# A change to a kernel

A Trainium2 kernel in Tile for eight cores. Each change is traced through the code before it is run; then its result is given, and at the end why.

## The inputs

From the reference program:

~~~python
D_MODEL = 1024
BATCH = 1
SEQ = 512
DEPTH = 2
CTX_LEN = 256
GRID_W = 64
HEAD_DIM = 64
FOURIER_W = 256
FOURIER_GROUPS = 4
ATTN_HEADS = 6
ATTN_KV_HEADS = 2
ATTN_GROUP = ATTN_HEADS // ATTN_KV_HEADS
ATTN_W = ATTN_HEADS * HEAD_DIM
KV_W = ATTN_KV_HEADS * HEAD_DIM
RWKV_HEADS = 6
RWKV_W = RWKV_HEADS * HEAD_DIM
MIX_W = FOURIER_W + ATTN_W + RWKV_W
WINDOW = 128
BLOCK = 128
ROPE_BASE = 10000.0
DECAY_LORA = 64
ICLR_LORA = 64
GATE_LORA = 128
CONV_W = 3
FFN_DIM = 2752
N_MOD = 9
NORM_EPS = 1e-6
GN_EPS = 64e-5
IN_WIDTHS = (FOURIER_W, ATTN_W, KV_W, KV_W, RWKV_W, RWKV_W, RWKV_W, DECAY_LORA, DECAY_LORA, ICLR_LORA, ICLR_LORA, GATE_LORA)
IN_W = FOURIER_W + ATTN_W + 2 * KV_W + 3 * RWKV_W + 2 * DECAY_LORA + 2 * ICLR_LORA + GATE_LORA
kernel_name = 'hybrid_fourier_swa_rwkv7_prefix_dit'
_drawn_inputs = setup_float32
def setup_float32(seed: int = 0) -> dict:
    key = jax.random.key(0)
    ks = jax.random.split(key, 32)
    L, D, F = DEPTH, D_MODEL, FFN_DIM
    f32 = jnp.float32
    def nrm(i, shape, scale):
        return jax.random.normal(ks[i], shape, f32) * scale
    return {
        'x': nrm(0, (BATCH, SEQ, D), 1.0),
        'c': nrm(1, (BATCH, D), 1.0),
        'ctx': nrm(2, (BATCH, CTX_LEN, D), 1.0),
        'c_ctx': nrm(3, (D,), 1.0),
        'mod_w': nrm(4, (L, D, N_MOD * D), 0.5 * D ** -0.5),
        'mod_b': nrm(5, (L, N_MOD * D), 0.02),
        'norm_g': 1.0 + nrm(6, (L, 6, D), 0.05),
        'ffn1_wi': nrm(7, (L, D, 2 * F), D ** -0.5),
        'ffn1_wo': nrm(8, (L, F, D), F ** -0.5),
        'mix_w_in': nrm(9, (L, D, IN_W), D ** -0.5),
        'mix_w_out': nrm(10, (L, MIX_W, D), MIX_W ** -0.5),
        'attn_sink': nrm(11, (L, ATTN_HEADS), 0.5),
        'rwkv_conv': nrm(12, (L, CONV_W, 3 * RWKV_W), 0.2).at[:, CONV_W // 2].add(1.0),
        'rwkv_w0': jax.random.uniform(ks[13], (L, 2, RWKV_W), f32, -6.0, 1.0),
        'rwkv_w2': nrm(14, (L, 2, DECAY_LORA, RWKV_W), 0.1),
        'rwkv_a0': nrm(15, (L, 2, RWKV_W), 0.5),
        'rwkv_a2': nrm(16, (L, 2, ICLR_LORA, RWKV_W), 0.5 * ICLR_LORA ** -0.5),
        'rwkv_g2': nrm(17, (L, GATE_LORA, RWKV_W), GATE_LORA ** -0.5),
        'rwkv_k_k': 0.85 + nrm(18, (L, RWKV_W), 0.05),
        'rwkv_k_a': 1.0 + nrm(19, (L, RWKV_W), 0.05),
        'rwkv_r_k': nrm(20, (L, RWKV_HEADS, HEAD_DIM), 0.1),
        'rwkv_ln_g': 1.0 + nrm(21, (L, RWKV_W), 0.05),
        'rwkv_ln_b': nrm(22, (L, RWKV_W), 0.02),
        'ffn2_wi': nrm(23, (L, D, 2 * F), D ** -0.5),
        'ffn2_wo': nrm(24, (L, F, D), F ** -0.5),
    }
def setup_float32(seed=0):
    import zlib
    import numpy as np
    out = dict(_drawn_inputs(seed))
    spreads = {}
    factors = {'attn_sink': 64.0,
     'rwkv_w2': 4.426,
     'rwkv_k_k': 15.117,
     'rwkv_k_a': 3.852,
     'rwkv_ln_g': 13.609,
     'rwkv_ln_b': 33.991}
    for name, (base, spread) in spreads.items():
        noise = np.random.default_rng([zlib.crc32(name.encode()), seed]).standard_normal(out[name].shape)
        drawn = base * np.exp(spread * noise) if base else spread * noise
        out[name] = jnp.asarray(drawn.astype(out[name].dtype))
    for name, factor in factors.items():
        out[name] = (out[name] * factor).astype(out[name].dtype)
    return out
def setup_inputs():
    return {k: jnp.asarray(v).astype(jnp.bfloat16) for k, v in setup_float32(0).items()}
~~~

## The kernel

This version passes the check below. Parts that the changes do not touch are left out, as marked.

~~~python
import numpy as np
import ml_dtypes
import concourse.bass as bass
from concourse import mybir
from concourse.kernels.custom_comms import mesh
F32 = mybir.dt.float32
BF = mybir.dt.bfloat16
ALU = mybir.AluOpType
ACT = mybir.ActivationFunctionType
AX = mybir.AxisListType
G8 = [list(range(8))]
AXES = ("core_a", "core_b", "hbm")
# ... lines 13 to 18 left out
O_F, O_Q, O_K, O_V, O_R, O_LW, O_LA, O_G = 0, 256, 640, 768, 896, 2048, 2176, 2304
# ... lines 20 to 31 left out
def _consts():
# ... lines 33 to 36 left out
    same = blk[:, None] == blk[None, :]
    lt = s[:, None] < s[None, :]
    le = s[:, None] <= s[None, :]
    st = [same & lt, same & lt.T]
# ... lines 41 to 54 left out
    i2 = np.concatenate([np.eye(64), np.eye(64)], 0).astype(np.float32)
# ... lines 56 to 66 left out
    rope = np.zeros((8, 128, 2, 2, 96), np.float32)
# ... lines 68 to 83 left out
        for R in range(8):
# ... lines 85 to 92 left out
        for R in range(8):
# ... lines 94 to 117 left out
PER_CORE = ("rope", "amask", "dft", "oh")
# ... lines 119 to 122 left out
class _Kern:
    def __init__(self, tc, ins, outs):
        self.tc, self.nc, self.ins, self.outs = tc, tc.nc, ins, outs
        self.flip = 0
    def ps(self, shape, dt=F32, tag="ps"):
        return self.psum.tile(shape, dt, name=tag, tag=tag, bufs={"ps": 5, "at": 2, "atp": 1}[tag])
    def after(self, dma, inst):
        if inst is not None:
            self.tc.add_manual_dep(dma.ins, inst.ins.name, mybir.DependencyInfo(mybir.DependencyClass.Sync, mybir.DependencyReason.DATA), reason="pace")
        return dma
    def load(self, out, in_):
        d = self.nc.sync.dma_start(out=out, in_=in_)
        self.after(d, self.gate)
        return d
    def feed(self, inst, n=1):
        self.gate = inst
# ... lines 139 to 144 left out
        mesh.tile_mesh_alltoall_device(self.tc, out, in_, replica_groups=G8, stream=stream)
    def copy(self, out, in_):
        self.flip ^= 1
        if self.flip:
            self.nc.scalar.copy(out, in_)
        else:
            self.nc.vector.tensor_copy(out, in_)
    def acopy(self, out, in_):
        self.nc.scalar.copy(out, in_)
    def vcopy(self, out, in_):
        self.nc.vector.tensor_copy(out, in_)
    def tt(self, out, a, b, op, eng=None):
        (eng or self.nc.vector).tensor_tensor(out=out, in0=a, in1=b, op=op)
    def stt(self, out, a, s, b, op0, op1):
        self.nc.vector.scalar_tensor_tensor(out=out, in0=a, scalar=s, in1=b, op0=op0, op1=op1)
    def mm(self, out, lhsT, rhs, start=True, stop=True):
        return self.nc.tensor.matmul(out, lhsT, rhs, start=start, stop=stop)
# ... lines 162 to 164 left out
        nc.scalar.activation(tmp, x, ACT.Exp, scale=-1.0)
        nc.scalar.activation(tmp, tmp, ACT.Ln, bias=self.b_one[0:n])
        nc.scalar.activation(out, tmp, ACT.Exp, scale=-1.0)
    def run(self):
        tc, nc, ins = self.tc, self.nc, self.ins
        self.gate = None
# ... lines 171 to 173 left out
        with tc.sbuf_pool(name="cst", bufs=1) as cst, tc.sbuf_pool(name="wts", bufs=2) as wts, \
# ... lines 175 to 178 left out
            with tc.sbuf_pool(name="ffnA", bufs=1, reuse_waits="tile") as p:
                self.rounds([self.ffn_in(0, 0, c, p) for c in range(3)])
                rest = self.ffn(0, 0, p, [], lambda c: self.chain(self.ffn_post(0, 0, c), self.mix_in(0, c)))
                self.drain(rest)
            self.mixer(0)
            with tc.sbuf_pool(name="ffnB", bufs=1, reuse_waits="tile") as p:
# ... lines 185 to 187 left out
                self.drain(rest)
            self.mixer(1)
            with tc.sbuf_pool(name="ffnC", bufs=1, reuse_waits="tile") as p:
                self.rounds([self.chain(self.mix_post(1, c), self.ffn_in(1, 1, c, p)) for c in range(2)])
                rest = self.ffn(1, 1, p, [], lambda c: self.chain(self.ffn_post(1, 1, c), self.final(c, p)))
                self.drain(rest)
# ... lines 194 to 198 left out
    def step(g):
        if g is not None:
            next(g, None)
    @staticmethod
    def drain(gens):
        for g in gens:
            for _ in g:
                pass
    @staticmethod
    def rounds(gens):
        live = list(gens)
# ... lines 210 to 218 left out
    def setup(self):
        tc, nc, ins, cst = self.tc, self.nc, self.ins, self.cst
# ... lines 221 to 224 left out
        C = {}
# ... lines 226 to 241 left out
        def ld(k):
# ... lines 243 to 246 left out
            src = h[bass.ds(pid, 1)].squeeze(0) if k in PER_CORE else h[:]
            self.load(t[:], src)
            C[k] = t
        self.C = C
        ld("ident")
        self.ident = C["ident"]
# ... lines 253 to 262 left out
        e0 = cst.tile([128, 96], BF, name="e0")
        nc.vector.memset(e0[:], 0.0)
        nc.vector.memset(e0[0:1, :], 1.0)
        self.e0 = e0
        self.RhT = cst.tile([128, 12, 96], BF, name="RhT")
        nc.gpsimd.memset(self.RhT[:], 0.0)
        self.xs = [cst.tile([128, 8, 32], F32, name="x%d" % c) for c in range(3)]
        pt = self.ps([128, 8, 96], BF)
        for k in range(8):
            nc.tensor.transpose(pt[:, k, :], xt[:, k * 128:(k + 1) * 128], self.ident[0:96, 0:96])
        for c in range(3):
            self.copy(self.xs[c][:], pt[:, :, 32 * c:32 * c + 32])
        pr = self.ps([128, 2, 128], BF)
        for i in range(2):
            nc.tensor.transpose(pr[:, i, :], rows[:, i, :], self.ident[:])
        rT = cst.tile([128, 2, 128], F32, name="rT")
# ... lines 279 to 283 left out
        th = cst.tile([128, 16], F32, name="cth")
        self.sigmoid(th[:], cT, th[:])
        scT = self.scT = cst.tile([128, 8, 2], BF, name="scT")
        self.tt(scT[:].rearrange("p k c -> p c k"), th[:].rearrange("p (c k) -> p c k", c=2), cT.rearrange("p (c k) -> p c k", c=2), ALU.mult)
        self.modA = cst.tile([128, L, 3, 8, 2], F32, name="modA")
        self.modB = cst.tile([128, L, 3, 8, 2], F32, name="modB")
        self.modC = cst.tile([128, L, 3, 8, 2], F32, name="modC")
        self.arT = cst.tile([128, 2, 6, 192], BF, name="arT")
        nc.gpsimd.memset(self.arT[:], 0.0)
        self.qzl = cst.tile([128, 3, 2, 64], BF, name="qzl")
        nc.gpsimd.memset(self.qzl[:], 0.0)
        self.qzc = cst.tile([128, 2, 3, 32], BF, name="qzc")
        nc.gpsimd.memset(self.qzc[:], 0.0)
        self.mbs = cst.tile([128, 8, 2, 128], BF, name="mbs")
        nc.gpsimd.memset(self.mbs[:], 0.0)
        self.lw2 = cst.tile([128, 2, 384], BF, name="lw2")
# ... lines 300 to 307 stand in the diff
        self.feed(self.msend, 3)
        self.gate = None
        mpc.__exit__(None, None, None)
        self.ld, self.arrs = ld, arrs
    def mods(self, l, mw, stream):
        nc, ins, mp = self.nc, self.ins, self.nrm
        for kk in range(4):
            self.load(mw[:, kk * 2:kk * 2 + 2, :], ins["mod_w"][l].rearrange("(k p) f -> p k f", p=128)[:, kk * 2:kk * 2 + 2, :])
        yield
        pm = self.ps([128, 9, 2])
        for k in range(8):
            if k == 4:
                yield
            for t in range(9):
                nc.tensor.matmul(pm[:, t, :], mw[:, k, t * 128:(t + 1) * 128], self.scT[:, k, :], start=k == 0 and t == 0, stop=k == 7, skip_group_check=True)
        msend = mp.tile([128, 18], F32, name="msend")
        self.msend = nc.vector.tensor_tensor(out=msend[:].rearrange("p (t c) -> p t c", c=2), in0=pm[:],
                                             in1=self.mbT[:, l, :].unsqueeze(2).to_broadcast([128, 9, 2]), op=ALU.add)
        mall = mp.tile([128, 8, 18], F32, name="mall")
        self.gather(mall[:], msend[:], stream)
        mv = mall[:].rearrange("p r f -> p (r f)").rearrange("p (i k c) -> p i k c", i=9, k=8)
        for j in range(3):
            gp = self.gT[:, l, 2 * j, :].unsqueeze(2).to_broadcast([128, 8, 2])
            gq = self.gT[:, l, 2 * j + 1, :].unsqueeze(2).to_broadcast([128, 8, 2])
            self.stt(self.modA[:, l, j], mv[:, 3 * j + 1], 1.0, gp, ALU.add, ALU.mult)
            nc.vector.tensor_copy(self.modB[:, l, j], mv[:, 3 * j])
            self.stt(self.modC[:, l, j], mv[:, 3 * j + 2], 0.5 if j != 1 else 1.0, gq, ALU.mult, ALU.mult)
    def rstd_of(self, c, pieces):
# ... lines 336 to 339 left out
        yield
        ms = self.ps([128, 32])
        for k in range(8):
            self.mm(ms[:], self.ones[:], sq[:, k, :], k == 0, k == 7)
# ... lines 344 to 372 left out
    def load_ffn(self, l, which):
        nc, ins, pid = self.nc, self.ins, self.pid
# ... lines 375 to 394 left out
    def ffn(self, l, which, p, pend, make_tail):
        tc, nc, ins = self.tc, self.nc, self.ins
# ... lines 397 to 400 left out
        def F(c, ft):
# ... lines 402 to 405 left out
            pg = self.ps([128, 2, 256])
# ... lines 407 to 411 left out
            tg = p.tile([128, 256], F32, name="tg", bufs=3)
# ... lines 413 to 420 left out
                po = self.ps([128, 2, 8, 32], tag="at")
# ... lines 422 to 431 left out
        st = self.step
# ... lines 433 to 440 left out
        with tc.manual_schedule(engines={mybir.EngineType.PE}):
            if pend:
                g1, g2 = pend
                FF(0, 0); st(g1); FF(0, 1); st(g1); FF(0, 2); st(g2)
                W(0, (0, 1)); st(g2); W(0, (2, 3)); FF(1, 0); st(g2); FF(1, 1); FF(1, 2)
                self.drain(pend)
# ... lines 447 to 450 left out
            if n == 3:
                FF(2, 0)
                st(t[0]); W(1, (0, 1)); st(t[0]); W(1, (2, 3)); FF(2, 1); st(t[0]); FF(2, 2)
                st(t[1]); W(2, (0, 1)); st(t[1]); W(2, (2, 3))
                self.feed(first[-1], 2 if (l, which) == (0, 1) else 99)
                self.drain(t[0:1])
            else:
                st(t[0]); W(1, (0, 1)); st(t[0]); W(1, (2, 3)); st(t[0])
                self.drain(t[0:1])
        return t[1:]
    def ffn_post(self, l, which, c):
        po = self.ps([128, 8, 32])
        recv = self.recvs[l, which, c]
        for r in range(8):
            self.mm(po[:].rearrange("p k t -> p (k t)"), self.ident[:], recv[:, r, :], r == 0, r == 7)
        yield from self.postnorm(l, 2 * which, c, [(0, po[:])])
    def load_mix(self, l):
        src = self.ins["mix_w_in"][l].rearrange("(k p) f -> p k f", p=128)
        def w(k):
            if k == 0:
                self.w_in = self.wmix.tile([128, 8, IN_W], BF, name="w_in", offset=0)
            self.load(self.w_in[:, k], src[:, k])
        return [lambda k=k: w(k) for k in range(8)] + [lambda: self.load_mix_small(l)]
    def load_mix_small(self, l):
        nc, ins = self.nc, self.ins
# ... lines 476 to 483 stand in the diff
        for i, k in enumerate(("rwkv_k_k", "rwkv_k_a", "rwkv_r_k", "rwkv_ln_g", "rwkv_ln_b")):
            a = ins[k][l:l + 1]
            if k == "rwkv_r_k":
                a = a.rearrange("o h d -> o (h d)")
            self.load(pr[:, i, :], a.to_broadcast([96, 384]))
        sk = self.wmix.tile([128, 6], BF, name="sink", offset=59904)
        self.load(sk[:], ins["attn_sink"][l:l + 1].to_broadcast([128, 6]))
# ... lines 491 to 496 left out
        self.g2, self.prow, self.sink = g2, pr, skf
        diag = self.wmix.tile([128, 27, 128], BF, name="diag", offset=38912)
        self.after(nc.gpsimd.tensor_tensor(out=diag[:], in0=self.ident[:].unsqueeze(1).to_broadcast([128, 27, 128]),
                                           in1=self.convT[:, l, :].unsqueeze(2).to_broadcast([128, 27, 128]), op=ALU.mult), self.gate)
        self.diag = diag
    def load_wout(self, l):
        wo = self.wmix.tile([128, 8, D], BF, name="w_out", offset=38912)
        src = self.ins["mix_w_out"][l].rearrange("(k p) f -> p k f", p=128)
        for kk in range(2):
            self.load(wo[:, 4 * kk:4 * kk + 4], src[:, 4 * kk:4 * kk + 4])
        self.w_out = wo
    def mixer(self, l):
        tc, nc, C = self.tc, self.nc, self.C
        ident = self.ident
        w = self.w_in
        with tc.sbuf_pool(name="mix%d" % l, bufs=1) as p:
            h = self.hm
            def proj(ps_ap, cols):
                for k in range(8):
                    self.mm(ps_ap, cols(k), h[:, k, 0:96], k == 0, k == 7)
            mixT = p.tile([128, 8, 96], BF, name="mixT")
            with tc.manual_schedule(engines={mybir.EngineType.PE, mybir.EngineType.DVE, mybir.EngineType.Activation, mybir.EngineType.Pool}):
                self.mix_pre(p, l, proj)
                self.rwkv_a(p, l, mixT)
# ... lines 521 to 526 stand in the diff
                self.out_proj(mixT, range(0, 5), (0,), n)
                if l == 0:
                    mods = self.mods(1, self.wmix.tile([128, 8, 1152], BF, name="mw1", offset=9216), "mods1")
                    self.step(mods)
                self.rwkv_ya()
                self.out_proj(mixT, range(0, 5), (1,), n)
                if l == 0:
                    self.step(mods)
                self.rwkv_c(p, l, mixT)
                self.out_proj(mixT, range(5, 8), (0, 1), n)
                if l == 0:
                    self.drain([mods])
    def out_proj(self, mixT, fts, halves, n):
        for i in halves:
            for d4 in range(4):
                dt = 4 * i + d4
                for ft in fts:
                    self.nc.tensor.matmul(self.halves[i][:, d4, 0:n], self.w_out[:, ft, dt * 128:(dt + 1) * 128], mixT[:, ft, 0:n],
                                          start=ft == 0 and d4 == 0, stop=ft == 7, skip_group_check=True)
    def fourier1(self, p, pz, ft):
        for R in range(8):
            self.mm(pz[:, ft, :], self.fvall[:, R, ft * 128:(ft + 1) * 128], self.C["dft"][:, R, :], R == 0, R == 7)
    def fourier2(self, p, pz, mixT):
        nc, C = self.nc, self.C
        cz = p.tile([128, 2, 192], BF, name="cz")
        nc.scalar.copy(cz[:], pz[:])
        py = self.ps([128, 2, 96], tag="at")
        for ft in range(2):
            self.mm(py[:, ft, :], C["cd"][:, 0, :], cz[:, ft, 0:96], True, False)
            self.mm(py[:, ft, :], C["cd"][:, 1, :], cz[:, ft, 96:192], False, True)
        nc.scalar.copy(mixT[:, 0:2, :], py[:])
    def attention(self, p, l, kall, fvall, mixT):
        nc, C = self.nc, self.C
        ident = self.ident
# ... lines 561 to 570 left out
        def S(j):
            s = p.tile([128, 768], F32, name="asc", tag="t%d" % (1 + j % 2))
            mx = p.tile([128, 2], F32, name="amx", bufs=2)
            for i in range(2):
                ps = self.ps([128, 384], tag="at")
                self.mm(ps[:], self.qzl[:, j].rearrange("p e t -> p (e t)"), kall[:, 4 * i:4 * i + 4, :].rearrange("p r t -> p (r t)"))
                nc.vector.tensor_tensor_reduce(out=s[:, i * 384:(i + 1) * 384], in0=ps[:], in1=am[:, 4 * i:4 * i + 4, :].rearrange("p r t -> p (r t)"),
                                               scale=1.0, scalar=self.sink[:, j:j + 1] if i == 0 else mx[:, 0:1], op0=ALU.add, op1=ALU.max,
# ... lines 579 to 598 left out
            ps = self.ps([96, 256], tag="at")
# ... lines 600 to 630 left out
        for a, j, hs, fs in ((0, 0, slice(0, 2), slice(0, 64)), (0, 2, slice(2, 3), slice(64, 128)),
                             (64, 0, slice(0, 1), slice(0, 64)), (64, 1, slice(1, 3), slice(64, 128))):
            k = hs.stop - hs.start
            self.tt(o[a:a + 64, hs, :], pol[a:a + 64, hs, fs], rd[a:a + 64, hs].unsqueeze(2).to_broadcast([64, k, 64]), ALU.mult)
        if l == 0:
            oc = p.tile([96, 2, 64], BF, name="aoc")
            self.tt(oc[:], poc, rd[0:96, 3:5].unsqueeze(2).to_broadcast([96, 2, 64]), ALU.mult)
        yield
        pt = self.ps([128, 3, 96], BF)
        for e in range(2):
            es_ = slice(64 * e, 64 * e + 64)
            for j in range(3):
                nc.tensor.transpose(pt[es_, j, 0:64], o[es_, j, :], ident[es_, es_])
        nc.scalar.copy(mixT[:, 2:5, 0:64], pt[:, :, 0:64])
        if l == 0:
            pt2 = self.ps([128, 2, 3, 32], BF)
            for e in range(2):
                for g in range(2):
                    nc.tensor.transpose(pt2[64 * e:64 * e + 64, g].rearrange("p t c -> p (t c)"), oc[:, g, :], ident[0:96, 0:96])
            for e in range(2):
                es_ = slice(64 * e, 64 * e + 64)
                self.vcopy(mixT[es_, 2:5, 64:96], pt2[es_].rearrange("p g t c -> p (g t) c")[:, e::2])
    def mix_pre(self, p, l, proj):
        nc, C = self.nc, self.C
        w, h, pr, cum = self.w_in, self.hm, self.prow, C["cum"]
        ident = self.ident
        id96 = ident[0:96, 0:96]
        zs = [slice(0, 384), slice(384, 768)]
        def v2(t):
            return t.rearrange("p (z c) -> p z c", z=2)
        def bz(t):
            return t.unsqueeze(1).to_broadcast([96, 2, 384])
        def h6(t):
            return t.rearrange("p (h d) -> p h d", h=6)
        bnd = p.tile([128, 8, 4], BF, name="bnd")
        nc.vector.tensor_copy(bnd[:, :, 0:2], h[:, :, 0:64:63])
        nc.vector.tensor_copy(bnd[:, :, 2:4], h[:, :, 64:96:31])
        ball = p.tile([128, 8, 32], BF, name="ball")
        self.gather(ball[:], bnd[:].rearrange("p k b -> p (k b)"), "halo")
# ... lines 670 to 695 stand in the diff
            for c in range(2):
# ... lines 697 to 702 stand in the diff
        zp = p.tile([128, 9, 100], BF, name="zp")
        rkv = self.rkv = p.tile([96, 3, 384], BF, name="rkv")
        r, k, v = rkv[:, 0, :], rkv[:, 1, :], rkv[:, 2, :]
        def project(g):
            pz = self.ps([128, 3, 100])
            for t in range(3):
                for kk in range(8):
                    self.mm(pz[:, t, :], w[:, kk, O_R + (3 * g + t) * 128:O_R + (3 * g + t + 1) * 128], h[:, kk, :], kk == 0, kk == 7)
            gs = slice(3 * g, 3 * g + 3)
            nc.vector.tensor_copy(zp[:, gs, 0:66:65], pz[:, :, 96:98])
# ... lines 713 to 727 stand in the diff
            for t, sc in dst:
                nc.scalar.activation(t[:, zs[z]], pc[:], ACT.Exp, scale=sc)
        arT = self.arT
        bT = p.tile([128, 6, 96], BF, name="bT")
        kTt = p.tile([128, 6, 96], BF, name="kTt")
        def featmaj(src, dst):
            pt = self.ps([128, 6, 96], BF)
            for j in range(6):
                nc.tensor.transpose(pt[:, j, :], src[:, j * 128:(j + 1) * 128], id96)
            if isinstance(dst, int):
                nc.scalar.copy(arT[0:64, 0, :, dst * 96:dst * 96 + 96], pt[0:64])
                nc.vector.tensor_copy(arT[64:128, 1, :, dst * 96:dst * 96 + 96], pt[64:128])
            else:
                nc.scalar.copy(dst[:], pt[:])
        Pin, Pinv, Pex, Pend = [p.tile([96, 768], BF, name=n) for n in ("Pin", "Pinv", "Pex", "Pend")]
        project(1)
        for z in range(2):
            cumul(z, z, (Pinv, -1.0), (Pin, 1.0))
        na = p.tile([96, 768], BF, name="na", tag="b")
        m1 = p.tile([96, 768], BF, name="m1", tag="kd")
        nc.vector.tensor_scalar(out=na[:], in0=at_[:], scalar1=-0.5, scalar2=-0.5, op0=ALU.mult, op1=ALU.add)
        nc.vector.tensor_scalar(out=m1[:], in0=at_[:], scalar1=0.5, scalar2=-0.5, op0=ALU.mult, op1=ALU.add)
        self.tt(v2(m1[:]), v2(m1[:]), bz(pr[:, 1, :]), ALU.mult)
        project(0)
        conv(1)
        naP = p.tile([96, 768], BF, name="naP")
        naE = p.tile([96, 768], BF, name="naE")
        at, rt, bt, kt = [p.tile([96, 768], BF, name=n) for n in ("at", "rt", "bt", "kt")]
        nc.vector.tensor_scalar(out=m1[:], in0=m1[:], scalar1=1.0, scalar2=None, op0=ALU.add)
        self.tt(naP[:], na[:], Pinv[:], ALU.mult)
# ... lines 758 to 761 left out
        for z in range(2):
            cumul(2 + z, z, (Pex, 1.0))
        self.tt(Pinv[:], m1[:], Pinv[:], ALU.mult)
        ss = p.tile([96, 6], F32, name="kkss")
        nc.vector.tensor_reduce(out=ss[:], in_=h6(sq[:]), axis=AX.X, op=ALU.add)
        nc.vector.tensor_scalar(out=ss[:], in0=ss[:], scalar1=1e-24, scalar2=None, op0=ALU.max)
        rn = p.tile([96, 6], F32, name="kkrn")
        nc.gpsimd.tensor_tensor(out=rn[:], in0=ss[:], in1=self.nhalf[0:96, 0:1].to_broadcast([96, 6]), op=ALU.pow)
        project(2)
        self.tt(v2(kt[:]), bz(k), v2(Pinv[:]), ALU.mult)
        conv(0)
        self.tt(v2(rt[:]), bz(r), v2(Pin[:]), ALU.mult)
        kkn = p.tile([96, 384], BF, name="kkn")
        self.stt(h6(kkn[:]), h6(kkr[:]), -1.0, rn[:].unsqueeze(2).to_broadcast([96, 6, 64]), ALU.mult, ALU.mult)
        self.tt(v2(at[:]), bz(kkn[:]), v2(Pex[:]), ALU.mult)
        self.tt(v2(bt[:]), bz(kkn[:]), v2(naP[:]), ALU.mult)
        pq = self.ps([128, 4, 96])
        for t in range(3):
            proj(pq[:, t, :], lambda k, t=t: w[:, k, O_Q + t * 128:O_Q + (t + 1) * 128])
# ... lines 781 to 789 stand in the diff
        pf = self.ps([96, 384])
# ... lines 791 to 817 stand in the diff
        ident = self.ident
        id96 = ident[0:96, 0:96]
        pr = self.prow
        at, rt, bT, kTt, kkn, na, naE, m1, Pend, qr, t2, gate, conv, lw = self.pre
        arT = self.arT
        rkv = self.rkv
        k = rkv[:, 1, :]
        def v2(t):
            return t.rearrange("p (z c) -> p z c", z=2)
        def bz(t):
            return t.unsqueeze(1).to_broadcast([96, 2, 384])
        mE = Pend
        S = self.wmix.tile([96, 12, 4, 96], BF, name="S", offset=0)
        mk, lev = C["mask"], C["lev"]
        def score(qi, j):
            z = j // 3
            pc = self.ps([96, 2, 2, 96])
            self.mm(pc[:].rearrange("p e q t -> p e (q t)"), (bT, kTt)[qi][:, j, :], arT[:, :, j, :])
            self.tt(S[:, 2 * j:2 * j + 2, 2 * qi, :], pc[:, :, 0, :], mk[:, z:z + 1, 0:96].to_broadcast([96, 2, 96]), ALU.mult)
            nc.scalar.copy(S[:, 2 * j:2 * j + 2, 2 * qi + 1, :], pc[:, :, 1, :])
        def xt(nm, o):
            return self.wmix.tile([96, 12, 96], BF, name=nm, tag=nm, offset=o, bufs=2)
        def levmul(out, i, eng, zz=(0, 1)):
            for z in zz:
                us = slice(6 * z, 6 * z + 6)
                eng.tensor_tensor(out=out[:, us, :], in0=S[:, us, 0, :], in1=lev[:, i, z:z + 1, :].to_broadcast([96, 6, 96]), op=ALU.mult)
        def qmask(q):
            for z in range(2):
                us = slice(6 * z, 6 * z + 6)
                nc.gpsimd.tensor_tensor(out=S[:, us, q, :], in0=S[:, us, q, :], in1=mk[:, z:z + 1, 96:192].to_broadcast([96, 6, 96]), op=ALU.mult)
        for j in range(6):
            score(0, j)
        XT, X = xt("XT", 18432), xt("X", 23040)
        for g in range(2):
            us = slice(6 * g, 6 * g + 6)
            levmul(XT, 0, nc.vector, (g,))
# ... lines 854 to 866 stand in the diff
        PT = p.tile([128, 768], F32, name="PT", tag="t1")
        Dg = p.tile([128, 12, 64], F32, name="Dg")
        LV = p.tile([96, 12, 64], BF, name="LV", tag="Pin")
        bend = kend = None
        self.dec = (naE, na, m1, Pend, gate, Dg)
        lo, hi = slice(0, 64), slice(64, 128)
        ql, qc = self.qzl, self.qzc
        for i in range(1, 6):
            last = i == 5
            Gp = xt("Gp", 13824)
            XTn = xt("XT", 18432)
            Xn = None if last else xt("X", 23040)
            for g in range(3):
                us = slice(4 * g, 4 * g + 4)
                pc = self.ps([96, 4, 96])
                for u in range(4):
# ... lines 883 to 888 stand in the diff
                us = slice(4 * g, 4 * g + 4)
                if not last:
                    pa = self.ps([96, 4, 96])
                    for u in range(4):
                        self.mm(pa[:, u, :], XT[:, 4 * g + u, :], Gp[:, 4 * g + u, :])
                    self.acopy(Xn[:, us, :], pa[:])
                pb = self.ps([96, 4, 96])
                for u in range(4):
                    self.mm(pb[:, u, :], Gp[:, 4 * g + u, :], XT[:, 4 * g + u, :])
                if g == 1:
                    self.vcopy(XTn[:, us, :], pb[:])
                else:
                    self.acopy(XTn[:, us, :], pb[:])
            X, XT = Xn, XTn
            if i == 1:
# ... lines 904 to 919 stand in the diff
                    nc.scalar.activation(PT[:, z * 384:(z + 1) * 384], pc[:], ACT.Exp)
# ... lines 921 to 926 stand in the diff
                        self.mm(pc[:, u, :], S[:, 6 * g + u, 2, :], v[:, u * 64:u * 64 + 64])
                    self.copy(LV[:, 6 * g:6 * g + 6, :], pc[:])
                for dl, dc, a, ts in ((ql[lo, 0:2, 0], qc[lo, 0, 0:3:2], lo, slice(0, 2)), (ql[lo, 0:1, 1], qc[lo, 0, 1:2], hi, slice(0, 1)),
                                      (ql[hi, 1:3, 1], qc[hi, 1, 0:3:2], hi, slice(1, 3)), (ql[hi, 2:3, 0], qc[hi, 1, 1:2], lo, slice(2, 3))):
                    self.tt(dl, qr[a, ts, 0:64], t2[a, ts, 0:64], ALU.add)
                    if l == 0:
                        self.tt(dc, qr[a, ts, 64:96], t2[a, ts, 64:96], ALU.add, nc.gpsimd)
                pz = self.ps([128, 2, 192], tag="at")
                self.fourier1(p, pz, 0)
            elif i == 4:
                bend = p.tile([96, 768], BF, name="bend", tag="b")
                kend = p.tile([96, 768], BF, name="kend", tag="kd")
                self.fourier1(p, pz, 1)
                self.tt(v2(bend[:]), bz(kkn[:]), v2(naE[:]), ALU.mult)
                self.tt(v2(kend[:]), bz(k), v2(mE[:]), ALU.mult)
# ... lines 942 to 950 stand in the diff
        v = self.vc
        Dg = self.dec[5]
        WU = self.wmix.tile([96, 12, 2, 64], BF, name="WU", offset=27648)
        for g in range(3):
            pc = self.ps([96, 4, 2, 64])
            for uu in range(4):
# ... lines 957 to 974 stand in the diff
            nc.scalar.copy(mbs[:, 3 * g:3 * g + 3, z, 64:128], pcs[zg][:, :, 1, :])
        mbr = self.wmix.tile([128, 8, 256], BF, name="mbr", offset=30720)
        self.a2a(mbr[:], mbs[:].rearrange("p s z f -> p s (z f)"), "mb")
        self.rw = (S, WU, rt, mbr)
    def rwkv_b(self, p, l, att):
        tc, nc, C = self.tc, self.nc, self.C
        ident = self.ident
        S, WU, rt, mbr = self.rw
# ... lines 983 to 985 left out
        def rh(g):
            pc = self.ps([128, 4, 96])
            for uu in range(4):
                u = 4 * g + uu
                us = slice(u * 64, u * 64 + 64)
                for o, ts in ((slice(0, 64), slice(0, 64)), (slice(64, 128), slice(64, 96))):
                    self.mm(pc[o, uu, ts], WU[:, u, 0, :], S[:, u, 1, ts], True, False)
                    self.mm(pc[o, uu, ts], rt[:, us], ident[0:96, ts], False, True)
            nc.scalar.copy(RhT[0:64, 4 * g:4 * g + 4, 0:64], pc[0:64, :, 0:64])
            nc.scalar.copy(RhT[64:128, 4 * g:4 * g + 4, 64:96], pc[64:128, :, 64:96])
        def yl(hds):
            if 0 in hds:
                self.ya = self.ps([96, 384])
            for hd in hds:
                hs = slice(hd * 64, hd * 64 + 64)
                for z in range(2):
                    u = 6 * z + hd
                    nc.tensor.matmul(self.ya[:, hs], S[:, u, 1, :], WU[:, u, 1, :], start=hd == 0 and z == 0, stop=False, skip_group_check=True)
                    nc.tensor.matmul(self.ya[:, hs], S[:, u, 3, :], v[:, hs], start=False, stop=False, skip_group_check=True)
        self.step(att)
        self.step(att)
        rh(0)
        self.step(att)
        self.step(att)
# ... lines 1010 to 1012 left out
        A = lambda: self.step(att)
# ... lines 1014 to 1018 left out
        Zs = self.wmix.tile([128, 8, 2, 64], BF, name="Zs", offset=34816)
        nc.gpsimd.memset(Zs[64:128, 0, 0, :], 0.0)
        nc.gpsimd.memset(Zs[64:128, 7, 1, :], 0.0)
        mv = mbr[:].rearrange("p r (z f) -> p r z f", z=2)
        for i in range(15):
            ctx = i < 8
            ii = i % 8
            src = slice(64, 128) if ctx else slice(0, 64)
            dst = slice(64, 128) if i < 7 else slice(0, 64)
            for z in range(2):
# ... lines 1029 to 1037 stand in the diff
                f()
        Zr = self.Zr = self.wmix.tile([128, 8, 128], BF, name="Zr", offset=36864)
        self.a2a(Zr[:], Zs[:].rearrange("p r z f -> p r (z f)"), "mb")
        self.drain([att])
    def bonus(self, p):
        nc = self.nc
        pr = self.prow
        gate = self.dec[4]
        rkv = self.rkv
        r, k, v = rkv[:, 0, :], rkv[:, 1, :], rkv[:, 2, :]
# ... lines 1048 to 1052 left out
        self.tt(lg[:], pr[:, 3, :], gate[:], ALU.mult, eng)
        self.ro = (rk, lg)
    def bonus2(self, p):
        nc, pr, gate, v = self.nc, self.prow, self.dec[4], self.rkv[:, 2, :]
        rk, lg = self.ro
        eng = nc.gpsimd
        rs = p.tile([96, 6], F32, name="rks")
        nc.vector.tensor_reduce(out=rs[:], in_=rk[:].rearrange("p (h d) -> p h d", h=6), axis=AX.X, op=ALU.add)
        bg = p.tile([96, 384], F32, name="bg", tag="qr")
        self.tt(bg[:].rearrange("p (h d) -> p h d", h=6), v.rearrange("p (h d) -> p h d", h=6), rs[:].unsqueeze(2).to_broadcast([96, 6, 64]), ALU.mult, eng)
        self.tt(bg[:], bg[:], pr[:, 4, :], ALU.add, eng)
        self.tt(bg[:], bg[:], gate[:], ALU.mult, eng)
        self.ro = (lg, bg)
    def rwkv_ya(self):
        for hd in range(6):
            hs = slice(hd * 64, hd * 64 + 64)
            for z in range(2):
                u = 6 * z + hd
                self.nc.tensor.matmul(self.ya[:, hs], self.RhT[:, u, :], self.Zr[:, hd, z * 64:z * 64 + 64], start=False, stop=z == 1, skip_group_check=True)
    def rwkv_c(self, p, l, mixT):
        nc = self.nc
        lg, bg = self.ro
        ya = self.ya
# ... lines 1076 to 1085 stand in the diff
        o = p.tile([96, 384], BF, name="yo")
        self.tt(o[:], y[:].rearrange("p h d -> p (h d)"), bg[:], ALU.add)
        pt = self.ps([128, 3, 96], BF)
        for t in range(3):
            nc.tensor.transpose(pt[:, t, :], o[:, t * 128:(t + 1) * 128], id96)
        nc.scalar.copy(mixT[:, 5:8, :], pt[:])
    def final(self, c, p):
# ... lines 1093 to 1096 left out
        for k in range(8):
            nc.tensor.transpose(pt[:, k, :], xb[:, k, :], self.ident[:])
        xo = p.tile([32, 1024], BF, name="xo%d" % c)
        nc.scalar.copy(xo[:], pt[:].rearrange("p k f -> p (k f)"))
# ... lines 1101 to 1103 left out
        yield
~~~

## The check

Each version is built for the chip and then run in the instruction-level simulator with its race detector on. The run must end, and the outputs must be finite and agree with the reference within bounds. A version can fail by a data race, a semaphore race, a deadlock, NaN or inf, wrong values, a read of memory that it has not written, or a refusal by the build. The simulator fills memory that was never written with NaN and refuses most reads of bytes that still belong to an earlier tile. Tile gives a tile its slot at its first write; tiles of one tag take their slots in the order in which the code first writes them, while other ready work may be reordered; a deadlock over slots is found when the kernel is built.

## Change 1, to the kernel above

~~~diff
--- before.py
+++ after.py
@@ -300,8 +300,12 @@
         nc.gpsimd.memset(self.lw2[:], 0.0)
         self.la2 = cst.tile([128, 2, 384], BF, name="la2")
         nc.gpsimd.memset(self.la2[:], 0.0)
-        self.lb = cst.tile([128, 2, 768], BF, name="lb")
-        nc.gpsimd.memset(self.lb[:], 0.0)
+        self.lwi = cst.tile([128, 2, 96], BF, name="lwi")
+        self.lai = cst.tile([128, 2, 96], BF, name="lai")
+        for t in (self.lwi, self.lai):
+            nc.gpsimd.memset(t[:], 0.0)
+            nc.gpsimd.memset(t[64:65, 0, :], 1.0)
+            nc.gpsimd.memset(t[0:1, 1, :], 1.0)
         self.lq += self.load_ffn(0, 0)
         self.drain([self.mods(0, mp.tile([128, 8, 1152], BF, name="mw0"), "mods0")])
         self.feed(None, 2)
@@ -476,8 +480,8 @@
         for z in range(2):
             self.load(self.lw2[64 * z:64 * z + 64, z, :], ins["rwkv_w2"][l, z])
             self.load(self.la2[64 * z:64 * z + 64, z, :], ins["rwkv_a2"][l, z])
-        self.load(self.lb[0:1, 0, :], ins["rwkv_w0"][l:l + 1].rearrange("o z c -> o (z c)"))
-        self.load(self.lb[0:1, 1, :], ins["rwkv_a0"][l:l + 1].rearrange("o z c -> o (z c)"))
+            self.load(self.lw2[64 - 64 * z:65 - 64 * z, z, :], ins["rwkv_w0"][l:l + 1, z])
+            self.load(self.la2[64 - 64 * z:65 - 64 * z, z, :], ins["rwkv_a0"][l:l + 1, z])
         g2 = self.wmix.tile([128, 384], BF, name="g2", offset=55296)
         self.load(g2[:], ins["rwkv_g2"][l])
         pr = self.wmix.tile([96, 5, 384], BF, name="prow", offset=56064)
@@ -521,6 +525,7 @@
             kall, fvall = self.kall, self.fvall
             with tc.manual_schedule(engines={mybir.EngineType.PE, mybir.EngineType.DVE, mybir.EngineType.Activation}):
                 self.rwkv_wu(p)
+                self.fourier2(p, self.pz, mixT)
                 self.rwkv_b(p, l, self.attention(p, l, kall, fvall, mixT))
                 self.halves = [self.ps([128, 4, 96], tag="at") for i in range(2)]
                 n = 96 if l == 0 else 64
@@ -670,26 +675,15 @@
         pl = self.ps([128, 3, 96])
         for i, o in enumerate((O_LW, O_LA, O_G)):
             proj(pl[:, i, :], lambda k, o=o: w[:, k, o:o + 128])
-        lw_in = p.tile([128, 96], BF, name="lw_in")
-        nc.scalar.activation(lw_in[:], pl[:, 0, :], ACT.Tanh)
-        la_in = p.tile([128, 96], BF, name="la_in")
-        nc.scalar.copy(la_in[:], pl[:, 1, :])
+        lwi, lai = self.lwi, self.lai
+        for z in range(2):
+            hs = slice(64 * z, 64 * z + 64)
+            nc.scalar.activation(lwi[hs, z, :], pl[hs, 0, :], ACT.Tanh)
+        for z in range(2):
+            hs = slice(64 * z, 64 * z + 64)
+            nc.vector.tensor_copy(lai[hs, z, :], pl[hs, 1, :])
         tg = p.tile([128, 96], F32, name="lg_t")
         nc.scalar.activation(tg[:], pl[:, 2, :], ACT.Tanh, scale=0.5)
-        lg_in = p.tile([128, 96], BF, name="lg_in")
-        nc.vector.tensor_scalar(out=lg_in[:], in0=tg[:], scalar1=0.5, scalar2=0.5, op0=ALU.mult, op1=ALU.add)
-        wt = p.tile([96, 768], F32, name="wt", tag="t1")
-        at_ = p.tile([96, 768], BF, name="at_")
-        for src, wgt, j, dst in ((lw_in, self.lw2, 0, wt), (la_in, self.la2, 1, at_)):
-            for z in range(2):
-                px = self.ps([96, 384])
-                self.mm(px[:], src[:], wgt[:, z, :], True, False)
-                self.mm(px[:], self.e0[:], self.lb[:, j, z * 384:(z + 1) * 384], False, True)
-                nc.scalar.activation(dst[:, zs[z]], px[:], ACT.Tanh, scale=0.5)
-        pg = self.ps([96, 384])
-        self.mm(pg[:], lg_in[:], self.g2[:])
-        gate = p.tile([96, 384], BF, name="gate")
-        nc.scalar.copy(gate[:], pg[:])
         bv = ball[:].rearrange("p r (k c e) -> p c e k r", k=8, c=2)
         for e in range(2):
             tmp = p.tile([128, 2, 8, 8], F32, name="halo%d" % e)
@@ -697,6 +691,19 @@
                 self.tt(tmp[:, c], bv[:, c, 1 - e], C["oh"][:, e:e + 1, :].to_broadcast([128, 8, 8]), ALU.mult)
             with nc.allow_low_precision("one-hot selection is exact"):
                 nc.vector.tensor_reduce(out=h[:, :, 96 + e:100:2].rearrange("p k c -> p c k"), in_=tmp[:], axis=AX.X, op=ALU.add)
+        lg_in = p.tile([128, 96], BF, name="lg_in")
+        nc.vector.tensor_scalar(out=lg_in[:], in0=tg[:], scalar1=0.5, scalar2=0.5, op0=ALU.mult, op1=ALU.add)
+        wt = p.tile([96, 768], F32, name="wt", tag="t1")
+        at_ = p.tile([96, 768], BF, name="at_")
+        for src, wgt, dst in ((lwi, self.lw2, wt), (lai, self.la2, at_)):
+            for z in range(2):
+                px = self.ps([96, 384])
+                self.mm(px[:], src[:, z, :], wgt[:, z, :])
+                nc.scalar.activation(dst[:, zs[z]], px[:], ACT.Tanh, scale=0.5)
+        pg = self.ps([96, 384])
+        self.mm(pg[:], lg_in[:], self.g2[:])
+        gate = p.tile([96, 384], BF, name="gate")
+        nc.scalar.copy(gate[:], pg[:])
         lw = p.tile([96, 768], BF, name="lw", tag="t2")
         cst = -0.5 * float(np.exp(-0.5))
         nc.vector.tensor_scalar(out=lw[:], in0=wt[:], scalar1=1.0, scalar2=cst, op0=ALU.add, op1=ALU.mult)
@@ -713,15 +720,19 @@
             nc.scalar.copy(zp[:, gs, 1:65], pz[:, :, 0:64])
             nc.vector.tensor_copy(zp[:, gs, 66:100:33], pz[:, :, 98:100])
             nc.vector.tensor_copy(zp[:, gs, 67:99], pz[:, :, 64:96])
-        def conv(q):
-            pc = self.ps([96, 384])
-            for t3 in range(3):
+        cps = {}
+        def conv(q, t3s=range(3)):
+            if 0 in t3s:
+                cps[q] = self.ps([96, 384])
+            pc = cps[q]
+            for t3 in t3s:
                 t = q * 3 + t3
                 for j in range(3):
                     self.gate = self.mm(pc[0:64, t3 * 128:(t3 + 1) * 128], zp[:, t, j:j + 64], self.diag[:, j * 9 + t, :], j == 0, j == 2)
                 for j in range(3):
                     self.mm(pc[64:96, t3 * 128:(t3 + 1) * 128], zp[:, t, 66 + j:66 + j + 32], self.diag[:, j * 9 + t, :], j == 0, j == 2)
-            nc.scalar.copy(rkv[:, q, :], pc[:])
+            if 2 in t3s:
+                nc.scalar.copy(rkv[:, q, :], pc[:])
         def cumul(i, z, *dst):
             pc = self.ps([96, 384])
             self.mm(pc[:], cum[:, i, :], lw[:, zs[z]])
@@ -781,9 +792,6 @@
         proj(pq[:, 3, :], lambda k: w[:, k, O_K:O_K + 128])
         qs = p.tile([128, 4, 96], BF, name="qs")
         featmaj(kt, kTt)
-        nc.scalar.copy(qs[:], pq[:])
-        for z in range(2):
-            cumul(3 - z, z, (Pend, 1.0))
         featmaj(rt, 1)
         featmaj(at, 0)
         featmaj(bt, bT)
@@ -791,27 +799,33 @@
         for (o, a, n) in ((0, O_F, 256), (256, O_V, 128)):
             for kk in range(8):
                 self.mm(pf[:, o:o + n], h[:, kk, 0:96], w[:, kk, a:a + n], kk == 0, kk == 7)
-        pp = self.ps([128, 4, 96])
-        self.mm(pp[:].rearrange("p t q -> p (t q)"), C["perm"][:], qs[:].rearrange("p t q -> p (t q)"))
+        nc.scalar.copy(qs[:], pq[:])
         fvs = p.tile([96, 384], BF, name="fvs")
         nc.scalar.copy(fvs[:], pf[:])
         qr = p.tile([128, 4, 96], F32, name="qr")
         t2 = p.tile([128, 4, 96], F32, name="qr2")
         rope = C["rope"]
         nc.gpsimd.tensor_tensor(out=qr[:, 3:4], in0=qs[:, 3:4], in1=rope[:, 0, 1:2, :], op=ALU.mult)
-        self.tt(t2[:, 3:4], pp[:, 3:4], rope[:, 1, 1:2, :], ALU.mult)
-        kT = p.tile([128, 96], BF, name="kTs")
-        self.tt(kT[:], qr[:, 3], t2[:, 3], ALU.add)
-        self.tt(t2[:, 0:3], pp[:, 0:3], rope[:, 1, 0:1, :].to_broadcast([128, 3, 96]), ALU.mult)
-        kall = self.kall = p.tile([128, 8, 96], BF, name="kall")
-        fvall = self.fvall = p.tile([96, 8, 384], BF, name="fvall")
-        with self.tc.collective(replica_groups=G8, shared_outs=[kall[:], fvall[:]], sems=2, stream="kv") as cc:
-            s2, s3 = cc.sems
-            i2 = cc.remote_dma_broadcast_einops(kall[:], kT[:], remote_sem=s2, repeat="R p f -> S p R f")
-            i3 = cc.remote_dma_broadcast_einops(fvall[:], fvs[:], remote_sem=s3, repeat="R p f -> S p R f")
-            cc.wait_inc(s2, i2, acquire=[kall[:]])
-            cc.wait_inc(s3, i3, acquire=[fvall[:]])
-        nc.gpsimd.tensor_tensor(out=qr[:, 0:3], in0=qs[:, 0:3], in1=rope[:, 0, 0:1, :].to_broadcast([128, 3, 96]), op=ALU.mult)
+        def mid():
+            pp = self.ps([128, 4, 96])
+            self.mm(pp[:].rearrange("p t q -> p (t q)"), C["perm"][:], qs[:].rearrange("p t q -> p (t q)"))
+            for z in range(2):
+                cumul(3 - z, z, (Pend, 1.0))
+            yield
+            self.tt(t2[:, 3:4], pp[:, 3:4], rope[:, 1, 1:2, :], ALU.mult)
+            kT = p.tile([128, 96], BF, name="kTs")
+            self.tt(kT[:], qr[:, 3], t2[:, 3], ALU.add)
+            self.tt(t2[:, 0:3], pp[:, 0:3], rope[:, 1, 0:1, :].to_broadcast([128, 3, 96]), ALU.mult)
+            kall = self.kall = p.tile([128, 8, 96], BF, name="kall")
+            fvall = self.fvall = p.tile([96, 8, 384], BF, name="fvall")
+            with self.tc.collective(replica_groups=G8, shared_outs=[kall[:], fvall[:]], sems=2, stream="kv") as cc:
+                s2, s3 = cc.sems
+                i2 = cc.remote_dma_broadcast_einops(kall[:], kT[:], remote_sem=s2, repeat="R p f -> S p R f")
+                i3 = cc.remote_dma_broadcast_einops(fvall[:], fvs[:], remote_sem=s3, repeat="R p f -> S p R f")
+                cc.wait_inc(s2, i2, acquire=[kall[:]])
+                cc.wait_inc(s3, i3, acquire=[fvall[:]])
+            nc.gpsimd.tensor_tensor(out=qr[:, 0:3], in0=qs[:, 0:3], in1=rope[:, 0, 0:1, :].to_broadcast([128, 3, 96]), op=ALU.mult)
+        self.mid = mid()
         self.pre = (at, rt, bT, kTt, kkn, na, naE, m1, Pend, qr, t2, gate, conv, lw)
     def rwkv_a(self, p, l, mixT):
         tc, nc, C = self.tc, self.nc, self.C
@@ -854,13 +868,14 @@
             self.tt(XT[:, us], XT[:, us], id96.unsqueeze(1).to_broadcast([96, 6, 96]), ALU.add)
         LTs = [xt("LT", 9216), xt("LT", 9216)] + [p.tile([96, 12, 96], BF, name="LT%d" % i) for i in (3, 4)] + [None]
         levmul(LTs[0], 1, nc.vector)
+        self.step(self.mid)
         for g in range(2):
             pt = self.ps([96, 6, 96], BF)
             for u in range(6):
                 nc.tensor.transpose(pt[:, u, :], XT[:, 6 * g + u, :], id96)
             self.acopy(X[:, 6 * g:6 * g + 6, :], pt[:])
-        conv(2)
         levmul(LTs[1], 2, nc.gpsimd)
+        self.drain([self.mid])
         vh = rkv[:, 2, :].rearrange("p (h d) -> p h d", h=6)
         vm = p.tile([96, 6], F32, name="vm")
         v = self.vc = p.tile([96, 384], BF, name="vc")
@@ -883,6 +898,8 @@
                     m = self.mm(pc[:, u, :], LTs[i - 1][:, 4 * g + u, :], X[:, 4 * g + u, :])
                 self.tt(Gp[:, us, :], pc[:], id96.unsqueeze(1).to_broadcast([96, 4, 96]), ALU.add)
                 if i == 1:
+                    conv(2, (g,))
+                if i == 2:
                     score(1, 2 * g)
                     score(1, 2 * g + 1)
             for g in range(3):
@@ -904,16 +921,14 @@
                 self.lq += self.load_ffn(l, 1)
                 self.feed(m, 5)
                 self.load_wout(l)
+                levmul(LTs[2], 3, nc.gpsimd)
+            elif i == 2:
                 nc.vector.tensor_reduce(out=vm[:], in_=vh, axis=AX.X, op=ALU.add)
                 nc.vector.tensor_scalar(out=vm[:], in0=vm[:], scalar1=1.0 / 64, scalar2=None, op0=ALU.mult)
-                levmul(LTs[2], 3, nc.gpsimd)
                 self.tt(v[:].rearrange("p (h d) -> p h d", h=6), vh, vm[:].unsqueeze(2).to_broadcast([96, 6, 64]), ALU.subtract, nc.gpsimd)
                 levmul(LTs[3], 4, nc.gpsimd)
                 LTs[4] = xt("LT", 9216)
-                self.tt(naE[:], na[:], Pend[:], ALU.mult)
-            elif i == 2:
                 levmul(LTs[4], 5, nc.gpsimd)
-                self.tt(Pend[:], m1[:], Pend[:], ALU.mult)
                 for z in range(2):
                     pc = self.ps([128, 384])
                     self.mm(pc[:], C["tot"][:], lw[:, z * 384:(z + 1) * 384])
@@ -921,6 +936,8 @@
                 qmask(1)
                 qmask(3)
             elif i == 3:
+                self.tt(naE[:], na[:], Pend[:], ALU.mult)
+                self.tt(Pend[:], m1[:], Pend[:], ALU.mult)
                 for g in range(2):
                     pc = self.ps([96, 6, 64])
                     for u in range(6):
@@ -942,9 +959,8 @@
                 nc.gpsimd.tensor_tensor(out=Dg[:], in0=PT[:].rearrange("p (u j) -> p u j", j=64),
                                         in1=C["i2"][:].unsqueeze(1).to_broadcast([128, 12, 64]), op=ALU.mult)
                 self.bonus(p)
-            else:
-                self.fourier2(p, pz, mixT)
         self.ra = (S, XT, at, LV, bend, kend, rt)
+        self.pz = pz
     def rwkv_wu(self, p):
         nc = self.nc
         S, XT, at, LV, bend, kend, rt = self.ra
@@ -957,18 +973,29 @@
                 u = 4 * g + uu
                 self.mm(pc[:, uu, 0, :], XT[:, u, :], at[:, u * 64:u * 64 + 64])
                 self.mm(pc[:, uu, 1, :], XT[:, u, :], LV[:, u, :])
-            self.copy(WU[:, 4 * g:4 * g + 4], pc[:])
+            if g == 1:
+                self.acopy(WU[:, 4 * g:4 * g + 4], pc[:])
+            else:
+                self.vcopy(WU[:, 4 * g:4 * g + 4], pc[:])
         mbs = self.mbs
         pcs = [self.ps([128, 3, 2, 64]) for _ in range(4)]
-        for o, rs in ((slice(0, 64), slice(0, 64)), (slice(64, 128), slice(64, 96))):
+        def tr(out, a, b, start=False):
+            nc.tensor.matmul(out, a, b, start=start, stop=False, skip_group_check=True)
+        halves = ((slice(0, 64), slice(0, 64)), (slice(64, 128), slice(64, 96)))
+        for o, rs in halves:
+            for zg in range(4):
+                for hh in range(3):
+                    hd = 3 * (zg % 2) + hh
+                    us = slice((6 * (zg // 2) + hd) * 64, (6 * (zg // 2) + hd) * 64 + 64)
+                    tr(pcs[zg][o, hh, 1, :], kend[rs, us], v[rs, hd * 64:hd * 64 + 64], hh == 0)
+        for o, rs in halves:
             for zg in range(4):
                 for hh in range(3):
                     hd = 3 * (zg % 2) + hh
                     u = 6 * (zg // 2) + hd
                     us = slice(u * 64, u * 64 + 64)
-                    self.mm(pcs[zg][o, hh, 0, :], WU[rs, u, 0, :], bend[rs, us])
-                    self.mm(pcs[zg][o, hh, 1, :], bend[rs, us], WU[rs, u, 1, :], True, False)
-                    self.mm(pcs[zg][o, hh, 1, :], kend[rs, us], v[rs, hd * 64:hd * 64 + 64], False, True)
+                    tr(pcs[zg][o, hh, 0, :], WU[rs, u, 0, :], bend[rs, us])
+                    tr(pcs[zg][o, hh, 1, :], bend[rs, us], WU[rs, u, 1, :])
         for zg in range(4):
             z, g = zg // 2, zg % 2
             self.tt(mbs[:, 3 * g:3 * g + 3, z, 0:64], pcs[zg][:, :, 0, :], Dg[:, 6 * z + 3 * g:6 * z + 3 * g + 3, :], ALU.add)
@@ -1029,9 +1056,13 @@
                 R = ii if z == 0 else 7 - ii
                 Rn = (i + 1) % 8 if z == 0 else 7 - (i + 1) % 8
                 pc = self.ps([128, 64])
-                self.mm(pc[dst, :], ident[src, src], mv[src, R, z, 64:128], True, False)
-                m = self.mm(pc[dst, :], mv[src, R, z, 0:64], Zs[src, R, z, :], False, True)
-                nc.vector.tensor_copy(Zs[dst, Rn, z, :], pc[dst, :])
+                if i == 7:
+                    self.mm(pc[dst, :], ident[src, src], mv[src, R, z, 64:128], True, False)
+                m = self.mm(pc[dst, :], mv[src, R, z, 0:64], Zs[src, R, z, :], i != 7, True)
+                if i == 7:
+                    nc.vector.tensor_copy(Zs[dst, Rn, z, :], pc[dst, :])
+                else:
+                    self.tt(Zs[dst, Rn, z, :], pc[dst, :], mv[src, R, z, 64:128], ALU.add)
                 if i == 0 and z == 0:
                     self.gate = m
             for f in fill[i]:
@@ -1076,10 +1107,10 @@
         id96 = self.ident[0:96, 0:96]
         y2 = p.tile([96, 6, 64], F32, name="y2", tag="t1")
         nc.scalar.activation(y2[:].rearrange("p h d -> p (h d)"), ya[:], ACT.Square)
+        st = p.tile([96, 3, 6], F32, name="yst")
+        nc.vector.tensor_reduce(out=st[:, 0], in_=y2[:], axis=AX.X, op=ALU.add)
         y = p.tile([96, 6, 64], F32, name="y", tag="kksq")
         self.tt(y[:].rearrange("p h d -> p (h d)"), ya[:], lg[:], ALU.mult)
-        st = p.tile([96, 3, 6], F32, name="yst")
-        nc.vector.tensor_reduce(out=st[:, 0], in_=y2[:], axis=AX.X, op=ALU.add)
         nc.scalar.activation(st[:, 1], st[:, 0], ACT.Ln, bias=self.b_gn[0:96], scale=1.0 / 64)
         nc.scalar.activation(st[:, 2], st[:, 1], ACT.Exp, scale=-0.5)
         self.tt(y[:], y[:], st[:, 2].unsqueeze(2).to_broadcast([96, 6, 64]), ALU.mult)
~~~

### Trace

1. Hunks in the diff's order.
- setup: `lb` goes; `lwi` and `lai`, [128,2,96] BF in `cst`, come, with a row of ones at partition 64 (z=0) and at partition 0 (z=1).
- load_mix_small: `w0`/`a0` rows go into `lw2`/`la2`.
- mixer: `fourier2` runs after `rwkv_wu`, reading `self.pz`.
- mix_pre: the LoRA inputs go by halves, the halo selection moves ahead of the gates, and the bias matmul is dropped.
- conv: it may run by thirds, with its PSUM tile in `cps`.
- mix_pre tail: the `qs` copy moves later; `pp`, the `Pend` cumuls and the kv collective move into the generator `mid`.
- rwkv_a: it steps and drains `mid`; `conv(2)`, `score(1,..)`, `v`, `naE` and the `Pend` product move to later trips.
- rwkv_wu: fixed copy engines; the pcs matmuls are reordered with one start per bank half.
- rwkv_b: the seed add moves to VectorE except at i=7.
- rwkv_c: two instructions swap.

2. Bias rows. For z=0, `lw2[64 - 64 * z:65 - 64 * z, z, :]` is row 64. The weights fill rows 0..63, and rows 65..127 stay zero from the memset. On the other side, `lwi[64:65,0,:]` is 1 and `lwi[0:64,0,:]` holds the tanh, so the product is tanh·w2 + w0. For z=1 the bias is row 0, the weights are rows 64..127, `lwi[0:1,1,:]` is 1 and `lwi[64:128,1,:]` is the tanh. Does any later write destroy the ones? `lwi[hs, z, :]` covers only 0..63 at z=0 and 64..127 at z=1, in both layers. Both sides of the load are [1,384]. The `cst` pool shrinks: 3072 bytes leave and 768 come.

3. Readers of `pl`. ACT reads `pl[hs,0]` and DVE reads `pl[hs,1]`, which share a bank; the skill page on PSUM makes simultaneous reads by two engines a collision. Both go through one tile, and Tile serializes two engines on one bank within a tensor. Closed.

4. Earlier halo. DVE now meets the reduce of `ball` before `lg_in`. Could that close a cycle? The gather needs only `bnd`, made first on every core, so no core's send depends on `lg_in`. PE's gate matmul merely waits. `h[:, :, 96:100]` is still written before `project(1)`.

5. `qs` copied late. The "ps" tag has 5 slots. In order the tiles are pq, four featmaj tiles (kt, rt, at, bt), then pf, the sixth. If the slots rotate, pf on PE waits for pq, whose last reader is `nc.scalar.copy(qs[:], pq[:])`. On ACT that copy follows the featmaj copies and precedes the `fvs` copy; it needs no pf. ACT reaches it with PE stalled, so no cycle exists.

6. `mid`. The step writes pp, then two cumuls into `Pend`; then come two transpose tiles: 1+2+2 = 5 tiles. The drain issues the DVE reads of pp before any `Gp` add, so the sixth tile (pc of i=1, g=0) finds pp released by instructions ahead of it. Does `mid` read bytes that S at offset 0 has overwritten? It reads `qs`, `perm`, `cum`, `lw`, `rope`, `fvs`, `qr` and what it writes itself, and no `w_in`. `self.kall` is set inside the drain, before `kall, fvall = self.kall, self.fvall` and before fourier1 at i=3. `qr[:,0:3]` and `t2[:,0:3]` are written there too, ahead of the i=3 adds.

7. `Pend` order. cumul writes it in `mid`. At i=3 `naE = na*Pend` comes, then `Pend = m1*Pend`. At i=4 `bend` (tag "b", after `na`) reads naE, and `kend` (tag "kd", after `m1`) reads mE = Pend. The last reads of `na` and `m1` precede the first writes of the tag successors.

8. conv by thirds. At i=1, g=0 allocates `cps[2]`; g=1 writes columns 128..255; g=2 writes the last third and copies. Live tiles: this one plus one pc, at most three with overlap. A start in a later third clears bits, not data, and the earlier thirds are complete. `vm`, `v` read `rkv[:,2]` at i=2, after the copy; LV reads `v` at i=3.
Does `w_out`, at offset 38912 over `diag`, land too early? `self.feed(m,5)` gates on an m that precedes `conv(2,(2,))`, so the pacing edge no longer covers diag's last read. But `load_wout` is emitted after that conv, and Tile's release of `diag` depends on all its accessors; the gate is only reason="pace". The declaration of `wmix` is left out. Closed on the tile release.

9. Scores and levels. `score(1, 2*g)` and `score(1, 2*g+1)` at i=2 cover j=0..5 and fill S planes 2 and 3. `qmask(3)` comes at the end of i=2, and plane 2 is read at i=3. LTs[2] is made at i=1 and read at i=3; LTs[3] is made at i=2 and read at i=4. LTs[4], the third "LT" tile, needs LTs[0], last read at i=1, and is read at i=5.

10. pcs accumulation. Each pcs tile is 3·2·64·4 = 1536 bytes, in one bank. Half 0..63, zg=0: hh=0 starts, clearing the bits over the bank in quadrants 0 and 1 and writing [0,1,:]; hh=1 and hh=2 find clear bits and overwrite. Second pass: `[o,hh,0,:]` finds clear bits and overwrites; `[o,hh,1,:]` finds set bits and adds. Half 64..127 starts separately in quadrants 2 and 3, with row tile 64..95, so the row tiles never share a bank × quadrant. Zg=3 is alike, with us = (6+hd)·64, hd 3..5. No matmul sets stop; the skill page on PSUM says last_mm has no observable effect, and `skip_group_check=True` is passed. Slots: 3 WU tiles and 4 pcs against 5; the WU copies depend only on earlier matmuls.

11. fourier2. `pz` holds one "at" slot through rwkv_wu, which uses only "ps"; `py` takes the other, and attention starts afterwards. `self.pz = pz` is set after the loop.

12. rwkv_b. i=0: src = dst = 64..127, start True, and the add reads PSUM `pc[dst]` with SBUF `mv[src]`: one PSUM operand, same partitions. i=7: src 64..127, dst 0..63; the identity matmul starts, the second has start `i != 7` = False and adds, then the copy. i=14: src = dst = 0..63. The sum is the same.

13. rwkv_c: the reduce needs only y2, the product only ya and lg. The swap alters no value.

14. Weighing. No fault stands. The riskiest access is the load of `w_out` over `diag`, whose last reader now follows the gate instruction; it closes on the release of `diag`, which depends on every accessor. Next are the unstopped pcs groups, closed by `skip_group_check=True` on each of their matmuls and by last_mm having no observable effect; the start at `hh == 0` of each half only clears the bits. The forecast is a pass, with some doubt over left-out lines.

Verdict before the run: it passes the check (chance of passing: 86 in 100).

### Result

The version passed the check.

## Why change 1 passed

A near version deadlocked:

~~~text
concourse.bass_interp.DeadlockException: Deadlock detected!
Tile sinkf_2823 (needed by I-2824, InstMemset from kernel.py::496) is waiting for a slot of tag 'offset=59936 bytes=32 bufs=1 align_bytes=32' of pool 'wmix' (bufs=1); all of that tag's slots are held by sinkf_570.
Tile mbr_1859 (needed by I-1862, InstRemoteDMABroadcastHostgenTriggerAnt from custom_comms/mesh.py::135) is waiting for a slot of tag 'offset=30720 bytes=4096 bufs=1 align_bytes=32' of pool 'wmix' (bufs=1); live tiles on the bytes of that tag's free slots: w_in_406.
[cut]
~~~

From that version to this one:

~~~diff
--- before.py
+++ after.py
@@ -796,5 +796,11 @@
         featmaj(at, 0)
         featmaj(bt, bT)
+        pf = self.ps([96, 384])
+        for (o, a, n) in ((0, O_F, 256), (256, O_V, 128)):
+            for kk in range(8):
+                self.mm(pf[:, o:o + n], h[:, kk, 0:96], w[:, kk, a:a + n], kk == 0, kk == 7)
         nc.scalar.copy(qs[:], pq[:])
+        fvs = p.tile([96, 384], BF, name="fvs")
+        nc.scalar.copy(fvs[:], pf[:])
         qr = p.tile([128, 4, 96], F32, name="qr")
         t2 = p.tile([128, 4, 96], F32, name="qr2")
@@ -802,12 +808,6 @@
         nc.gpsimd.tensor_tensor(out=qr[:, 3:4], in0=qs[:, 3:4], in1=rope[:, 0, 1:2, :], op=ALU.mult)
         def mid():
-            pf = self.ps([96, 384])
-            for (o, a, n) in ((0, O_F, 256), (256, O_V, 128)):
-                for kk in range(8):
-                    self.mm(pf[:, o:o + n], h[:, kk, 0:96], w[:, kk, a:a + n], kk == 0, kk == 7)
             pp = self.ps([128, 4, 96])
             self.mm(pp[:].rearrange("p t q -> p (t q)"), C["perm"][:], qs[:].rearrange("p t q -> p (t q)"))
-            fvs = p.tile([96, 384], BF, name="fvs")
-            nc.scalar.copy(fvs[:], pf[:])
             for z in range(2):
                 cumul(3 - z, z, (Pend, 1.0))
~~~

The fragile place is the late `mid` generator and the bytes of `w_in`. `w_in` is [128, 8, 2432] in BF at offset 0, 38912 bytes per partition. `rwkv_a` puts `S` at offset 0 of the same pool; its first write is in `score(0, j)`, ahead of `self.step(self.mid)`. So the reads of `w_in` belong ahead of the scores: one that PE meets only after all six cannot run.

The passing version keeps that: the `pf` matmuls, the last printed readers of `w`, stand in `mix_pre`, and `mid` reads only `qs`, `fvs` and other tiles outside those bytes.

The near version had those matmuls inside `mid`. `S` could not take its bytes until `w_in` was released, and that release needed `pf`, queued on PE behind six score matmuls. With five "ps" slots, the sixth score tile waits for a slot freed only by writes to `S`. No instruction in that ring can go first. The message fits: `mbr_1859`, at offset 30720, inside those 38912 bytes, is blocked by live `w_in_406`; the `sinkf_2823` wait is likely downstream. The entry for `S` is likely in the cut part. The bytes come from the code, the blocking tile from the message. The build found it, so nothing reached a chip.

The trace in hindsight. Step 6 decided it: it asked whether `mid` reads bytes under `S` and closed on "no `w_in`", which is exactly what the near version broke, though it framed this as an overwritten read where the builder reports a slot deadlock. Step 14 ranked `w_out` over `diag` as riskiest and did not name this place.

Step 8 is false in "at most three with overlap": PE can issue three `pc` tiles beside `cps[2]`, so at least four, of five slots.

Step 8 also rested on the left-out pool declaration of `wmix`. The result settles the `diag` and unstopped-group doubts for the simulator only.

To carry over. When reads are moved into a generator that is stepped later, check that none still reads a tile whose bytes another tile takes, by a fixed offset, before that step; the new tile then waits for a read queued behind it.
